# A change to a kernel

A Trainium2 kernel in Tile. Each change is traced through the code before it is run; then its result is given, and at the end why.

## The inputs

From the reference program:

~~~python
D_MODEL = 1024
BATCH = 1
SEQ = 256
DEPTH = 2
EPS = 1e-6
HEAD_DIM = 64
ATTN_PATTERNS = ((128, 1), (512, 4), (2048, 16))
N_ATTN_GROUPS = 3
HEADS_PER_GROUP = 8
N_ATTN_HEADS = N_ATTN_GROUPS * HEADS_PER_GROUP
ATTN_WIDTH = N_ATTN_HEADS * HEAD_DIM
ATTN_OUT_WIDTH = HEADS_PER_GROUP * HEAD_DIM
ROPE_THETA = 10000.0
SSD_WIDTH = 2 * D_MODEL
SSD_HEAD_DIM = 64
SSD_HEADS = SSD_WIDTH // SSD_HEAD_DIM
SSD_GROUPS = 8
SSD_HEADS_PER_GROUP = SSD_HEADS // SSD_GROUPS
SSD_STATE = 128
SSD_CHUNK = 128
SSD_CONV = 4
SSD_XBC_WIDTH = SSD_WIDTH + 2 * SSD_GROUPS * SSD_STATE
LRU_BLOCKS = 16
LRU_BLOCK_WIDTH = 80
LRU_WIDTH = LRU_BLOCKS * LRU_BLOCK_WIDTH
LRU_CONV = 4
LRU_C = 8.0
N_BRANCHES = 3
IN_SPLITS = (ATTN_WIDTH, ATTN_WIDTH, ATTN_WIDTH, SSD_WIDTH, SSD_XBC_WIDTH, SSD_HEADS,
             LRU_WIDTH, LRU_WIDTH, N_BRANCHES * D_MODEL)
IN_COLS = sum(IN_SPLITS)
MOE_GROUPS = 4
EXPERTS_PER_GROUP = 8
N_EXPERTS = MOE_GROUPS * EXPERTS_PER_GROUP
TOP_K = 2
~~~

The reference program's inputs, by name, type and shape:

~~~text
x: float32 [1, 256, 1024]
c: float32 [1, 1024]
positions: int32 [1, 256]
ada_w: float32 [2, 1024, 6144]
ada_b: float32 [2, 6144]
norm1_g: float32 [2, 1024]
norm2_g: float32 [2, 1024]
w_in: float32 [2, 1024, 16416]
ssd_conv_w: float32 [2, 4, 4096]
ssd_conv_b: float32 [2, 4096]
ssd_dt_bias: float32 [2, 32]
ssd_a_log: float32 [2, 32]
ssd_d: float32 [2, 32]
ssd_norm_g: float32 [2, 2048]
lru_conv_w: float32 [2, 4, 1280]
lru_conv_b: float32 [2, 1280]
lru_w_r: float32 [2, 16, 80, 80]
lru_b_r: float32 [2, 1280]
lru_w_i: float32 [2, 16, 80, 80]
lru_b_i: float32 [2, 1280]
lru_lambda: float32 [2, 1280]
w_br_attn: float32 [2, 512, 1024]
w_br_ssd: float32 [2, 2048, 1024]
w_br_lru: float32 [2, 1280, 1024]
w_out: float32 [2, 1024, 1024]
router_wg: float32 [2, 1024, 4]
router_bg: float32 [2, 4]
router_we: float32 [2, 1024, 4, 8]
router_be: float32 [2, 4, 8]
exp_w_gate: float32 [2, 32, 1024, 512]
exp_w_up: float32 [2, 32, 1024, 512]
exp_w_down: float32 [2, 32, 512, 1024]
final_g: float32 [1024]
~~~

## The kernel

This version passes the check below. Parts that the changes do not touch are left out, as marked.

~~~python
import math
from collections import deque
from contextlib import ExitStack, nullcontext
import numpy as np
import concourse.bass as bass
import concourse.tile as tile
from concourse import mybir
F32 = mybir.dt.float32
F32R = mybir.dt.float32r
I32 = mybir.dt.int32
AF = mybir.ActivationFunctionType
OP = mybir.AluOpType
AX = mybir.AxisListType
DEPTH = 2
EPS = 1e-6
NEG = -1e30
CAP = 64
N_PAGES, N_HALF = 42, 11
DENSE, BRANCH, OUT, MOE = (4, 8), (99, 9), (99, 4), (99, 0)
IF_AT, MOE_IF, MOE_CLAIM, MOE_LAST = 8, 6, 7, 3
LEAD, OUT_LEAD = 4, 3
Q0, K0, V0, Z0, X0, DT0, LG0, LX0, MG0 = 0, 1536, 3072, 4608, 6656, 10752, 10784, 12064, 13344
def _chunks():
    ch = []
    def put(kind, i, c0, n=512):
        ch.append((kind, i, [(c0, c0 + n)]))
# ... lines 27 to 51 left out
CHUNKS = _chunks()
CHUNK_W = [sum(hi - lo for lo, hi in pieces) for _, _, pieces in CHUNKS]
CHUNK_AT = [1024 * sum(CHUNK_W[:i]) for i in range(len(CHUNKS) + 1)]
def _straddles(i):
    return 0 < i < 10 and (128 * i) % 80 != 0
LRU_B = [0]
for _i in range(10):
    LRU_B.append(LRU_B[-1] + (4 if _straddles(_i) else 2))
_COLS = {}
# ... lines 61 to 65 left out
NCOL = _nc
MODC = _COLS["cw"][0]
_CONST = {}
# ... lines 69 to 71 left out
    def put(name, a):
        off = sum(p.shape[1] for p in parts)
        _CONST[name] = (off, off + a.shape[1])
        parts.append(np.ascontiguousarray(a, dtype=np.float32))
# ... lines 76 to 93 left out
CONSTS = _consts()
EARLY = _CONST["mask"][0]
def bc(ap, shape):
    return ap.to_broadcast(shape)
class Pages:
    def __init__(self, pool, n):
        self.pool, self.n, self.live, self.on_free = pool, n, 0, None
    def get(self, shape, dtype, name):
        assert self.live < self.n, name
        self.live += 1
        return self.pool.tile(shape, dtype, name=name, tag="page")
    def free(self, n=1):
        self.live -= n
        if self.on_free:
            self.on_free()
class Ring:
    def __init__(self, nc, pages, loads):
        self.nc, self.pages, self.loads = nc, pages, deque(loads)
        self.ready = deque()
        self.reserve = 0
        self.ahead = 8
        pages.on_free = self.pump
        self.on = False
    def start(self):
        self.on = True
        self.pump()
    def pump(self):
        while self.on and self.loads and len(self.ready) < self.ahead and self.pages.live < self.pages.n - self.reserve:
            self.issue()
    def issue(self):
        shape, src = self.loads.popleft()
        t = self.pages.get(shape, F32, "w")
        self.last = self.nc.sync.dma_start(t, src).ins
        self.ready.append(t)
    def take(self):
        if not self.ready:
            self.issue()
        t = self.ready.popleft()
        self.pump()
        return t
class Side:
    def __init__(self):
        self.clock, self.threads = 0, []
    def add(self, gen):
        self.threads.append([self.clock, gen])
    def tick(self, most=3):
        self.clock += 1
        n = 0
        for t in list(self.threads):
            if n >= most:
                break
            if t[0] <= self.clock:
                n += 1
                try:
                    t[0] = self.clock + next(t[1])
                except StopIteration:
                    self.threads.remove(t)
    def drain(self, keep=0):
        while len(self.threads) > keep:
            self.tick(99)
def trunk(tc, a, out):
    nc = tc.nc
    ctx = ExitStack()
    with ctx:
        cpool = ctx.enter_context(tc.tile_pool(name="const", bufs=1))
        small = ctx.enter_context(tc.tile_pool(name="small", bufs=1))
        ppool = ctx.enter_context(tc.tile_pool(name="pages", bufs=N_PAGES))
        psum = ctx.enter_context(tc.tile_pool(name="ps", bufs=1, space=bass.MemoryType.PSUM))
        Trunk(tc, nc, a, out, cpool, small, ppool, psum).run()
class Trunk:
    def __init__(self, tc, nc, a, out, cpool, small, ppool, psum):
        self.tc, self.nc, self.a, self.out = tc, nc, a, out
        self.cpool, self.small, self.psum = cpool, small, psum
        self.pages = Pages(ppool, N_PAGES)
        self.side = Side()
        self.table_op = None
    def const(self, name):
        lo, hi = _CONST[name]
        return self.cn[:, lo:hi]
    def col(self, l, name):
        lo, hi = _COLS[name]
        if lo < MODC:
            return self.modc[:, l, lo:hi]
        assert l == self.cols_of
        return self.cols[:, lo - MODC:hi - MODC]
    def k(self, shape, name, bufs=2, dtype=F32):
        return self.small.tile(shape, dtype, name=name, tag=name, bufs=bufs)
    def half(self, shape, name, dtype=F32):
        return self.small.tile(shape, dtype, name=name, tag="half", bufs=N_HALF)
    def warm(self, f, after):
        t = self.k([128, 1], "warm", 1)
        self.act(t, after, f, scale=0.0)
    def pm(self):
        t = self.psum.tile([128, 512], F32, name="pm", tag="pm", bufs=4)
        return t
    def ps(self):
        t = self.psum.tile([128, 512], F32, name="pside", tag="pside", bufs=4)
        return t
    def after(self, ins):
        return self.tc.issue_after(ins) if ins else nullcontext()
    def mm(self, o, l, r, start=True, stop=True):
        return self.nc.tensor.matmul(o, l, r, start=start, stop=stop, skip_group_check=True)
    def mm3(self, o, lh, ll, rh, rl, start, stop):
        self.mm(o, lh, rh, start, False)
        self.mm(o, lh, rl, False, False)
        self.mm(o, ll, rh, False, stop)
    def tr(self, o, i):
        self.nc.tensor.transpose(o, i, self.ident)
    def act(self, o, i, f, chain=False, **kw):
        if not chain and f in (AF.Copy, AF.Identity, AF.Square):
            self.nc.scalar.activation(out=o, in_=i, func=f, **kw)
            return
        with self.after(self.table_op):
            self.table_op = self.nc.scalar.activation(out=o, in_=i, func=f, **kw).ins
    def copy(self, o, i):
        self.nc.scalar.activation(out=o, in_=i, func=AF.Copy)
    def tt(self, o, x, y, op):
        self.nc.vector.tensor_tensor(out=o, in0=x, in1=y, op=op)
    def ts(self, o, x, s1, op0, s2=None, op1=None):
        if op1 is None:
            self.nc.vector.tensor_scalar(o, x, s1, None, op0=op0)
        else:
            self.nc.vector.tensor_scalar(o, x, s1, s2, op0=op0, op1=op1)
    def stt(self, o, x, s, y, op0, op1):
        self.nc.vector.scalar_tensor_tensor(out=o, in0=x, scalar=s, in1=y, op0=op0, op1=op1)
    def rmax(self, o, x):
        self.nc.vector.tensor_reduce(out=o, in_=x, axis=AX.X, op=OP.max)
    def rsum(self, o, x):
        self.nc.vector.tensor_reduce(out=o, in_=x, axis=AX.X, op=OP.add)
    def split_act(self, hi, lo, src):
        self.copy(hi, src)
        self.tt(lo, src, hi.bitcast(F32), OP.subtract)
    def run(self):
        nc, a = self.nc, self.a
        self.cn = self.cpool.tile([128, CONSTS.shape[1]], F32, name="cn")
        self.modc = self.cpool.tile([128, DEPTH, MODC], F32, name="modc")
        self.x = [self.pages.get([128, 1024], F32, f"x{b}") for b in range(2)]
        cT = self.cpool.tile([128, 8], F32, name="cT")
        pos = self.cpool.tile([128, 2], I32, name="pos")
        nc.scalar.dma_start(cT, a["c"])
        for b in range(2):
            nc.scalar.dma_start(self.x[b], a["x"][b * 128:(b + 1) * 128])
        nc.scalar.dma_start(self.modc, a["modc"])
        nc.scalar.dma_start(self.cn[:, 0:EARLY], a["consts"][:, 0:EARLY])
        nc.gpsimd.dma_start(pos, a["positions"])
        self.load_cols(0)
        self.ident = self.const("ident")
        self.eps = self.cpool.tile([128, 1], F32, name="eps")
        nc.vector.memset(self.eps, EPS)
        self.ler = self.cpool.tile([128, 128], F32R, name="ler")
        self.oner = self.cpool.tile([128, 1], F32R, name="oner")
        self.gtr = self.cpool.tile([128, 128], F32R, name="gtr")
        self.acol = [self.cpool.tile([128, 32], F32, name=f"acol{l}") for l in range(DEPTH)]
        ca = self.k([128, 8], "ca", 1)
        self.act(ca, cT, AF.Silu)
        self.c32 = self.cpool.tile([128, 8, 32], F32, name="c32")
        self.ca = ca
        jobs = self.jobs = [self.layer_jobs(l) for l in range(DEPTH)]
        loads = []
        for l in range(DEPTH):
            for phase in jobs[l]:
                loads += [j.loads[q] for j, q in phase if q is not None]
            loads += self.expert_loads(l)
        self.ring = Ring(nc, self.pages, loads)
        self.dense_claim()
        self.ring.reserve, self.ring.ahead = 6, 99
        self.ring.start()
        with self.after(self.ring.last):
            nc.sync.dma_start(self.cn[:, EARLY:], a["consts"][:, EARLY:])
        self.pos_in = pos
        for l in range(DEPTH):
            self.layer(l, jobs[l])
        self.final()
    def load_cols(self, l):
        self.cols = self.k([128, NCOL - MODC], "cols", 1)
        self.rows = self.k([128, 100], "rows", 1)
        self.nc.gpsimd.dma_start(self.cols, self.a["cols"][l])
        self.nc.gpsimd.dma_start(self.rows, self.a["rows"][l])
        self.cols_of = l
    def rope_tables(self, pos):
        nc = self.nc
        pf = self.k([128, 2], "pf", 1)
        nc.vector.tensor_copy(pf, pos)
        self.cos = self.cpool.tile([128, 2, 32], F32, name="cos")
        self.sin = self.cpool.tile([128, 2, 32], F32, name="sin")
        self.nsin = self.cpool.tile([128, 2, 32], F32, name="nsin")
        t = self.half([128, 2, 2, 32], "ang")
        ang, kk = t[:, 0], t[:, 1]
        for b in range(2):
            self.ts(ang[:, b], self.const("freq"), pf[:, b:b + 1], OP.mult)
        big = 12582912.0
        self.ts(kk, ang, 1.0 / (2 * math.pi), OP.mult, big, OP.add)
        self.ts(kk, kk, big, OP.subtract)
        c1 = 6.28125
        c2 = 0.0019350051879882812
        c3 = 2 * math.pi - c1 - c2
        for c in (c1, c2, c3):
            self.stt(ang, kk, -c, ang, OP.mult, OP.add)
        self.ts(ang, ang, math.pi - 1e-6, OP.min, -(math.pi - 1e-6), OP.max)
        self.act(self.sin, ang, AF.Sin)
        self.stt(kk, ang, -1.0, ang, OP.mult, OP.max)
        self.ts(kk, kk, -1.0, OP.mult, math.pi / 2, OP.add)
        self.act(self.cos, kk, AF.Sin)
        self.ts(self.nsin, self.sin, -1.0, OP.mult)
    def ada_job(self, l, n, kind, i):
        return Job(self, "ada", [([128, 2, 512], self.a["ada_w"][l, n, q]) for q in range(4)], (l, n, kind, i))
    def gate_page(self, l, i):
        g = self.gate[l, i] = self.pages.get([128, 1024], F32, "gate")
        src = self.a["ada_b"][l:l + 1, (2 + 3 * i) * 1024:(3 + 3 * i) * 1024]
        self.nc.gpsimd.dma_start(g, bass.AP(tensor=src.tensor, offset=src.offset, ap=[[0, 128], [1, 1024]]))
    def spread(self, p, row, start=True):
        self.mm(p, self.const("le")[0:1], row, start, True)
    def ada_finish(self, job):
        l, n, kind, i = job.arg
        co = self.half([128, 512], "cond")
        p = job.banks[0] if kind == "c" and l == self.l == 0 and i < 16 else self.ps()
        if kind == "g":
            self.copy(co, job.banks[0])
# ... lines 312 to 314 left out
            o = g[:, (i % 2) * 512:(i % 2) * 512 + 512]
            self.mm(p, bc(self.const("sel"), [128, 128]), co)
            self.tt(o, p, o, OP.add)
            return
        self.nc.vector.transpose(out=co, in_=job.banks[0])
        for b in range(4):
            self.mm(p[32 * b:32 * b + 32, 0:4], self.const("fold"), co.rearrange("p (t b r) -> p b t r", t=4, b=4)[:, b, :, 0])
        o = self.acol[l][:, i:i + 4]
        bias = {0: "bsc1", 8: "bsh1", 16: "bsc2", 24: "bsh2"}[i - i % 8]
        b = self.col(l, bias)[:, i % 8:i % 8 + 4]
        self.tt(o, p[:, 0:4], b, OP.add)
        if i < 8 or 16 <= i < 24:
            g = self.col(l, "n1" if i < 8 else "n2")[:, i % 8:i % 8 + 4]
            self.stt(o, o, 1.0, g, OP.add, OP.mult)
    def rstd(self, o, ss, n):
        self.act(o, ss, AF.Sqrt, scale=1.0 / n, bias=self.eps)
        self.nc.vector.reciprocal(o, o)
    def square(self, b, n, ss, junk):
        self.act(junk, self.x[b][:, 512 * n:512 * n + 512], AF.Square, accum_out=ss[:, n:n + 1])
        if n == 0:
            self.ts(ss[:, 0:1], ss[:, 0:1], 1.0 / 1024, OP.mult, EPS, OP.add)
    def rms(self, ss):
        r = self.k([128, 1], "rs", 4)
        self.act(r, ss[:, 1:2], AF.Sqrt, scale=1.0 / 1024, bias=ss[:, 0:1])
        self.nc.vector.reciprocal(r, r)
        return r
    def norm(self, b, junk):
        ss = self.k([128, 2], "ss", 4)
        for n in range(2):
            self.square(b, n, ss, junk[:, 512 * n:512 * n + 512])
        return self.rms(ss)
    def dense_claim(self):
        self.hT, self.hh, self.hl = [[self.pages.get([128, 4, 256], d, n) for h in range(2)]
                                     for n, d in (("hT", F32), ("hh", F32R), ("hl", F32R))]
    def dense_norm(self, l):
        self.dg = []
        for b in range(2):
            d = self.half([128, 128], "dg")
            self.ts(d, self.ident, self.norm(b, self.hh[b].rearrange("p k t -> p (k t)")), OP.mult)
            self.dg.append(d)
    def dense_x(self, h):
        for kp in (2 * h, 2 * h + 1):
            p = self.ps().rearrange("p (k t) -> p k t", k=2)
            for k in range(2):
                kc = 2 * kp + k
                for b in range(2):
                    self.mm(p[:, k, b * 128:(b + 1) * 128], self.x[b][:, kc * 128:(kc + 1) * 128], self.dg[b])
            self.dense_xT[kp] = p
    def dense_T(self, l, h):
        for i in range(2):
            s = slice(2 * i, 2 * i + 2)
            self.modulate(l, 0, 2 * h + i, self.dense_xT[2 * h + i])
            self.split_act(self.hh[h][:, s], self.hl[h][:, s], self.hT[h][:, s])
            self.prepare_to(2 * h + i + 1 if l else i + 1)
        self.pages.free()
    def modulate(self, l, which, kp, p):
        gs = self.acol[l][:, 16 * which:16 * which + 8]
        sh = self.acol[l][:, 16 * which + 8:16 * which + 16]
        for k in range(2):
            kc = 2 * kp + k
            o = self.hT[kc // 4][:, kc % 4]
            if k:
                self.act(o, p[:, k], AF.Identity, scale=gs[:, kc:kc + 1], bias=sh[:, kc:kc + 1])
            else:
                self.ts(o, p[:, k], gs[:, kc:kc + 1], OP.mult, sh[:, kc:kc + 1], OP.add)
    def x_T(self, kp, xn):
        p = self.ps().rearrange("p (k t) -> p k t", k=2)
        for k in range(2):
            kc = 2 * kp + k
            for b in range(2):
                self.tr(p[:, k, b * 128:(b + 1) * 128], xn[b][:, kc * 128:(kc + 1) * 128])
        return p
    def router_start(self, l):
        gs, sh = self.acol[l][:, 16:24], self.acol[l][:, 24:32]
        wr = self.k([128, 8, 36], "wr", 1)
        self.nc.gpsimd.dma_start(wr, self.a["w_router"][l])
        yield 1
        p = self.ps()
        for kc in range(8):
            self.mm(p[:, 0:36], bc(sh[:, kc:kc + 1], [128, 128]), wr[:, kc], kc == 0, kc == 7)
        self.rbias = self.k([128, 36], "rbias", 1)
        self.tt(self.rbias, p[:, 0:36], self.rows[:, 64:100], OP.add)
        self.tt(wr, wr, bc(gs[:, :, None], [128, 8, 36]), OP.mult)
        self.wr = wr
    def logits(self, n):
        if n == 0:
            self.lbank = self.pm()
        for kp in (2 * n, 2 * n + 1):
            p = self.x_T(kp, self.x)
            o = self.half([128, 2, 256], "xT")
            self.copy(o[:, 0], p[:, 0])
            self.nc.vector.tensor_copy(o[:, 1], p[:, 1])
            for k in range(2):
                kc = 2 * kp + k
                for b in range(2):
                    self.mm(self.lbank[:, b * 36:b * 36 + 36], o[:, k, b * 128:(b + 1) * 128], self.wr[:, kc], kc + b == 0, kc == 7)
    def layer_jobs(self, l):
# ... lines 412 to 418 left out
        for ci, (kind, i, _) in enumerate(CHUNKS):
            w = CHUNK_W[ci]
            at = a["w_in"][l:l + 1, CHUNK_AT[ci]:CHUNK_AT[ci + 1]].rearrange("o (q p k n) -> (o q) p k n", q=4, p=128, k=2)
            main.append(Job(self, "tok" if kind in "qkvm" else "feat", [([128, 2, w], at[q]) for q in range(4)], (l, kind, i), w))
            if ci == (2, 0)[l]:
                main.append(Job(self, "dt", [([128, 8, 32], a["w_dt"][l])], (l,)))
            if kind == "m":
                n, b = i
                lo, hi = {1: (0, 8), 0: (8, 10), 2: (10, 15)}[b]
                main.append(Job(self, "branch", [([128, 2, 512], a["w_br"][l, n, q]) for q in range(lo, hi)], (l, n, b)))
            if kind == "lg" and i == 1:
                main.append(Job(self, "lru", [([128, LRU_B[2 * q + 2] - LRU_B[2 * q], 128],
                                               a["lru_w"][l][:, LRU_B[2 * q]:LRU_B[2 * q + 2]]) for q in range(5)], (l,)))
            if ci >= (2, 0)[l] and extra:
                main.append(extra.pop(0))
            if kind in ("lx", "lxg", "lg") and gates:
                main.append(gates.pop(0))
        assert not extra and not gates
        loads = []
        for h in range(2):
            for n in range(2):
                loads += [([128, 2, 512], a["w_out"][l, n, 2 * h + q]) for q in range(2)]
        main.append(Job(self, "out", loads, (l,)))
        seq = [(j, q) for j in main for q in range(len(j.loads))]
        if l:
            return [seq]
        c = [[(j, q) for q in range(4)] for j in [self.ada_job(0, n, "c", i) for i, n in ((0, 2), (8, 0), (4, 3), (12, 1))]]
        B, C, X = ([(j, q) for q in range(4)] for j in (main[0], main[1], main[2]))
        return [c[0] + c[1][:3] + [(lambda: self.dense_x(0), None)] + c[1][3:],
                B[:2] + C[:1] + c[2] + c[3][:1] + [(lambda: self.dense_x(1), None)] + c[3][1:] + C[1:2] + X[:2],
                B[2:] + C[2:] + X[2:] + seq[12:]]
    def first_part(self, phases):
        l = 0
        self.dense_norm(l)
        self.nc.vector.tensor_copy(self.c32, bc(self.ca[:, :, None], [128, 8, 32]))
        self.rope_tables(self.pos_in)
        self.nc.vector.tensor_copy(self.ler, self.const("le"))
        self.nc.vector.tensor_copy(self.gtr, self.const("gt"))
        self.nc.vector.tensor_copy(self.oner, self.const("ones"))
        self.begin(phases[0])
        self.go_on()
        self.ring.ahead, self.ring.reserve = DENSE
        self.begin(phases[1], 0)
        self.dense_T(l, 0)
        self.go_on()
    def layer(self, l, phases):
        self.l = l
        self.dense_xT = {}
        self.layer_start(l)
        if l == 0:
            self.gate = {}
            E = mybir.EngineType
            with self.tc.manual_schedule(engines={E.PE, E.Activation, E.DVE, E.Pool}):
                self.first_part(phases)
        else:
            self.dense_norm(l)
            for h in range(2):
                self.dense_x(h)
        if l == 0:
            self.begin(phases[-1], 0)
        self.ring.ahead, self.ring.reserve = DENSE
        for h in range(1 - l, 2):
            self.dense_T(l, h)
        self.go_on()
        self.moe(l)
    def begin(self, jobs, lead=LEAD):
        self.seq, self.split_to = jobs, 0
        self.prepare_to(lead)
    def prepare_to(self, n):
        while self.split_to < min(n, len(self.seq)):
            j, q = self.seq[self.split_to]
            if q is not None:
                j.prepare(q)
            self.split_to += 1
    def go_on(self):
        pend = None
        for i, (j, q) in enumerate(self.seq):
            if q is None:
                j()
                continue
            if q == 0 and j.kind == "tok" and j.arg[1] == "m" and j.arg[2][1] != 1:
                self.ring.ahead, self.ring.reserve = BRANCH
            if j.kind == "out":
                self.ring.ahead, self.ring.reserve = OUT
                if q == 0:
                    self.xnh, self.xnl = [[self.pages.get([128, 1024], F32R, n) for b in range(2)] for n in ("xnh", "xnl")]
            self.prepare_to(i + (OUT_LEAD if j.kind == "out" else LEAD) + 1)
            j.product(q)
            if pend is not None:
                pend.finish()
                pend = None
            if q == len(j.loads) - 1:
                pend = j
            self.side.tick()
        if pend is not None:
            pend.finish()
        self.side.drain()
    def softplus(self, o, x, n):
        t = self.half([128, 4, n], "sp")
        u, s, q, p = (t[:, i] for i in range(4))
        self.stt(u, x, -1.0, x, OP.mult, OP.max)
        self.act(u, u, AF.Exp, scale=-1.0)
        self.ts(s, u, 2.0, OP.add)
        self.nc.vector.reciprocal(s, s)
        self.tt(s, s, u, OP.mult)
        self.tt(q, s, s, OP.mult)
        self.ts(p, q, 1.0 / 17, OP.mult)
        for c in (15, 13, 11, 9, 7, 5, 3):
            self.stt(p, p, 1.0 / c, q, OP.add, OP.mult)
        self.stt(p, p, 1.0, s, OP.add, OP.mult)
        self.ts(u, x, 0.0, OP.max)
        self.stt(o, p, 2.0, u, OP.mult, OP.add)
    def layer_start(self, l):
        self.xbc, self.yT, self.merged, self.rot = {}, {}, {}, {}
        self.lx, self.lg, self.vt = {}, {}, {}
        self.attn_left = 4
        self.ssd_done, self.rz = 0, None
        self.dt = None
    def dt_start(self, l, bank):
        t = self.half([128, 256], "dtT")
        self.copy(t, bank[:, 0:256])
        self.side.add(self.dt_part(l, t))
    def dt_part(self, l, dT):
        yield 1
        p = self.ps()
        for b in range(2):
            self.mm(p[:, b * 32:b * 32 + 32], dT[:, b * 128:(b + 1) * 128], self.const("fold"))
        xin = self.k([128, 74], "sp_x", 1)
        rows = self.rows
        for b in range(2):
            self.tt(xin[:, b * 32:b * 32 + 32], p[:, b * 32:b * 32 + 32], rows[:, 0:32], OP.add)
        self.ts(xin[:, 64:74], self.col(l, "lam"), -1.0, OP.mult)
        sp = self.k([128, 74], "sp_o", 2)
        self.softplus(sp, xin, 74)
        dt = sp[:, 0:64].rearrange("p (b h) -> p b h", b=2)
        self.k8 = self.k([128, 2, 10], "k8", 2)
        self.ts(self.k8[:, 0], sp[:, 64:74], 8.0, OP.mult)
        self.ts(self.k8[:, 1], sp[:, 64:74], -8.0, OP.mult)
        na = self.k([128, 32], "na", 1)
        self.act(na, rows[:, 32:64], AF.Exp)
        av = self.av = self.k([128, 2, 32], "av", 2)
        for b in range(2):
            self.stt(av[:, b], dt[:, b], -1.0, na, OP.mult, OP.mult)
        self.avp = self.k([128, 2, 2, 32], "avp", 2, F32R)
        self.split_act(self.avp[:, 0], self.avp[:, 1], av)
        yield 3
        p = self.ps()
        self.mm(p[:, 0:32], self.const("gt"), av[:, 0])
        self.dec = self.k([128, 32], "dec", 2)
        self.act(self.dec, p[:, 0:32], AF.Exp)
        self.dt = dt
    def chunk_done(self, job):
        l, kind, i = job.arg
        B = job.banks
        if kind in ("B", "C", "X"):
            page = self.pages.get([128, 4, 256], F32, "xbc" + kind)
            t0 = {"B": 16 + 4 * i, "C": 24 + 4 * i, "X": 4 * i}[kind]
            for t in range(4):
                self.conv(page[:, t], B[t // 2][:, (t % 2) * 256:(t % 2) * 256 + 256],
                          self.col(l, "cw")[:, (t0 + t) * 4:(t0 + t) * 4 + 4], self.col(l, "cb")[:, t0 + t:t0 + t + 1])
            self.act(page, page, AF.Silu)
            self.xbc[kind, i] = page
            if kind == "X" and i % 2:
                s = i // 2
# ... lines 583 to 622 left out
    def conv(self, o, src, w, b):
        self.act(o, src, AF.Identity, scale=w[:, 3:4], bias=b)
        for s in (1, 2, 3):
            self.stt(o[:, s:], src[:, :256 - s], w[:, 3 - s:4 - s], o[:, s:], OP.mult, OP.add)
    def rope(self, src, b):
        o = self.half([128, 6, 2, 32], "rot")
        t = self.half([128, 6, 2, 32], "rott")
        s4 = src[:, 0:384].rearrange("p (e h f) -> p e h f", e=2, h=6)
        self.tt(o.rearrange("p h e f -> p e h f"), s4, bc(self.cos[:, b][:, None, None, :], [128, 2, 6, 32]), OP.mult)
        self.tt(t[:, :, 0], s4[:, 1], bc(self.nsin[:, b][:, None, :], [128, 6, 32]), OP.mult)
        self.tt(t[:, :, 1], s4[:, 0], bc(self.sin[:, b][:, None, :], [128, 6, 32]), OP.mult)
        self.tt(o, o, t, OP.add)
        return o
    def attn_pair(self, l, hp):
        yield 1
        T = {}
# ... lines 639 to 652 left out
        sl = [slice(64 * j, 64 * j + 64) for j in range(2)]
# ... lines 654 to 661 left out
        for gs in ((0, 1), (2,)):
# ... lines 663 to 674 left out
        P = [[Pa[:, j], Pb[j]] for j in range(2)]
# ... lines 676 to 685 left out
        py = self.ps()
# ... lines 687 to 701 left out
        hi, lo = self.rot[0]
# ... lines 703 to 707 left out
    def ssd_groups(self, l, groups):
        yield 1
        while self.dt is None:
            yield 1
        for g in groups:
            yield from self.ssd_group(l, g)
        self.pages.free(2)
    def ssd_group(self, l, g):
        Bt = self.xbc["B", g // 4][:, g % 4]
        Ct = self.xbc["C", g // 4][:, g % 4]
        X = self.xbc["X", g // 2]
# ... lines 719 to 721 left out
        R = []
# ... lines 723 to 726 left out
        L = self.pages.get([128, 2, 4, 128], F32, "L")
        D = self.pages.get([128, 1024], F32, "D")
# ... lines 729 to 749 left out
        E = D[:, 768:1024].rearrange("p (j t) -> p j t", j=2)
# ... lines 751 to 783 left out
        hi = self.pages.get([128, 4, 256], F32R, "yzh")
        lo = self.pages.get([128, 4, 256], F32R, "yzl")
# ... lines 786 to 808 left out
    def third(self, u, name, dtype=F32):
        return self.pages.get([128, 4, 256], dtype, name) if u < 2 else self.half([128, 2, 256], name, dtype)
# ... lines 811 to 814 left out
        def x(i):
            return self.lx[i // 4][:, i % 4]
        def done(i):
            p = self.lp.pop(i)
            r, ig = self.lr[i // 4][:, i % 4], self.li[i // 4][:, i % 4]
            self.act(r, p[:, 0], AF.Sigmoid, bias=self.col(l, "lbr")[:, i:i + 1])
            self.act(ig, p[:, 1], AF.Sigmoid, bias=self.col(l, "lbi")[:, i:i + 1])
            self.act(self.lt[i // 4][:, i % 4], r, AF.Tanh, scale=self.k8[:, 0, i:i + 1])
            self.tt(ig, ig, x(i), OP.mult)
# ... lines 824 to 874 left out
    def wait(self, b):
        while b not in self.yT:
            self.side.tick(99)
        return self.yT[b]
    def branch_done(self, job):
        l, n, b = job.arg
        B = job.banks
# ... lines 882 to 911 left out
    def out_half(self, job, n):
        g = self.gate[job.arg[0], 0]
        sl = slice(512 * n, 512 * n + 512)
        for b in range(2):
            t = self.half([128, 512], "ot")
            self.tt(t, job.banks[2 * n + b], g[:, sl], OP.mult)
            self.tt(self.x[b][:, sl], self.x[b][:, sl], t, OP.add)
        if n == 0:
            self.ss = [self.k([128, 2], "ss", 4) for b in range(2)]
        for b in range(2):
            self.square(b, n, self.ss[b], self.half([128, 512], "sq"))
        self.logits(n)
    def out_done(self, job):
        self.out_half(job, 1)
        self.pages.free(5)
    def expert_loads(self, l):
        a, out = self.a, []
        for i in range(16):
            for w, nq in (("exp_g", 4), ("exp_u", 4), ("exp_d", 4)):
                for q in range(nq):
                    for e in (2 * i, 2 * i + 1):
                        out.append(([128, 2, 512], a[w][l, e, q]))
        return out
    def route(self, l, r):
        nc = self.nc
        R = self.half([128, 8, 64], "route")
# ... lines 938 to 942 left out
        for o, lo, hi in ((gl, 0, 4), (le.rearrange("p b g e -> p b (g e)"), 4, 36)):
# ... lines 944 to 952 left out
        def first_max(o, x, mx, wts, r, n):
            t = self.k([128, r, 1], f"rfm{r}", 2)
            self.rmax(mx, x)
            yield
            self.tt(o, x, bc(mx, [128, r, n]), OP.is_equal)
            yield
            self.tt(o, o, bc(wts[:, None, :], [128, r, n]), OP.mult)
            yield
            self.rmax(t, o)
            yield
            self.tt(o, o, bc(t, [128, r, n]), OP.is_equal)
            yield
        def experts():
            yield from first_max(o1, le, m1, self.const("w8"), 8, 8)
            self.stt(lx, o1, -3e38, le, OP.mult, OP.add)
            yield
            yield from first_max(o2, lx, m2, self.const("w8"), 8, 8)
        def groups():
            yield from first_max(oh, gl, m, self.const("w4"), 2, 4)
            self.tt(eg, gl, bc(m, [128, 2, 4]), OP.subtract)
            yield
            self.act(eg, eg, AF.Exp)
            yield
            self.rsum(pg, eg)
            yield
# ... lines 978 to 983 left out
        A = self.k([128, 2, 4, 8], "rA", 1, F32R)
# ... lines 985 to 988 left out
        ones = bc(self.oner, [128, 128])
# ... lines 990 to 1004 left out
        self.tt(w2, w1, e4, OP.mult)
        r8 = lambda ap: bc(ap.rearrange("p b g -> p (b g)")[:, :, None], [128, 8, 8])
        self.tt(o1, o1, r8(w1), OP.mult)
        self.tt(o2, o2, r8(w2), OP.mult)
# ... lines 1009 to 1012 left out
        def rest():
            self.stt(self.wo, self.pos, float(CAP) + 0.5, W, OP.is_gt, OP.mult)
            self.rmax(mf, p3[:, 0:32])
            nc.vector.tensor_copy(self.most, mf)
        return rest
    def moe(self, l):
        nc, ring, pages = self.nc, self.ring, self.pages
        r = []
        for b in range(2):
            r.append(self.rms(self.ss[b]))
        for b in range(2):
            self.act(self.xnh[b], self.x[b], AF.Copy, True, scale=r[b])
            self.stt(self.xnl[b], self.x[b], r[b], self.xnh[b].bitcast(F32), OP.mult, OP.subtract)
        self.warm(AF.Exp, r[1])
        rest = self.route(l, r)
        acol = self.acol[l]
        gs, sh = acol[:, 16:24], acol[:, 24:32]
        g2 = self.gate[l, 1]
        st = {}
        def gather(j):
            S = self.half([128, 2, 4, 64], "S", F32R)
            for b in range(2):
                self.tt(S[:, b], bc(self.const("slot")[:, None, :], [128, 4, 64]),
                        bc(self.pos[:, b, 4 * j:4 * j + 4][:, :, None], [128, 4, 64]), OP.is_equal)
            for kp in range(4):
                p = self.ps().rearrange("p (k s) -> p k s", k=2)
                for k in range(2):
                    kc = 2 * kp + k
                    for i, (b, part) in enumerate([(b, part) for b in range(2) for part in (self.xnh, self.xnl)]):
                        self.mm(p[:, k], part[b][:, kc * 128:(kc + 1) * 128], S[:, b].rearrange("p e s -> p (e s)"), i == 0, i == 3)
                for k in range(2):
                    kc = 2 * kp + k
                    o = xe[kc // 4][:, kc % 4]
                    if k % 2:
                        self.act(o, p[:, k], AF.Identity, scale=gs[:, kc:kc + 1], bias=sh[:, kc:kc + 1])
                    else:
                        self.ts(o, p[:, k], gs[:, kc:kc + 1], OP.mult, sh[:, kc:kc + 1], OP.add)
            st[j] = [xe, S]
        def ways_back(j):
# ... lines 1052 to 1056 left out
            ST = self.half([128, 2, 2, 128], "ST", F32R)
            nc.vector.tensor_copy(ST.rearrange("p i b t -> p (i b t)"), p)
            p = self.ps()
            for i in range(2):
# ... lines 1061 to 1064 left out
            ws = self.k([128, 2], "ws", 3)
            nc.vector.tensor_copy(ws, p[:, 0:2])
            st[j] = (st[j][0], ST, ws)
        def up_part(i):
# ... lines 1069 to 1071 left out
            for w in range(2):
                p = self.pm()
                for q in range(4):
                    wa, wb = ring.take(), ring.take()
                    for k in range(2):
                        kc = 2 * q + k
                        for e, wt in ((0, wa), (1, wb)):
                            self.mm(p[64 * e:64 * e + 64], xe[kc // 4][:, kc % 4, s0 + 64 * e:s0 + 64 * e + 64], wt[:, k], kc == 0, kc == 7)
                    pages.free(2)
                pb.append(p)
            av = self.half([128, 512], "ea")
            self.act(av, pb[0], AF.Silu)
            self.tt(av, av, pb[1], OP.mult)
            return av
        def turn(av):
            p = self.ps()
            for k in range(4):
                self.tr(p[:, k * 128:(k + 1) * 128], av[:, k * 128:(k + 1) * 128])
            aT = self.half([128, 4, 128], "eaT")
            self.copy(aT.rearrange("p k s -> p (k s)"), p)
            return aT
        def down_part(i, aT, last=False):
            yh, yl = ye
            ws = st[i // 2][2][:, i % 2:i % 2 + 1]
            for n in range(2):
                p = self.pm()
                for q in range(2):
                    wa, wb = ring.take(), ring.take()
                    for k in range(2):
                        kc = 2 * q + k
                        for e, wt in ((0, wa), (1, wb)):
                            self.mm(p[64 * e:64 * e + 64], aT[:, kc, 64 * e:64 * e + 64], wt[:, k], kc == 0, kc == 3)
                    pages.free(2)
                sl = slice(512 * n, 512 * n + 512)
                yt = self.half([128, 512], "yt")
                self.stt(yt, p, ws, g2[:, sl], OP.mult, OP.mult)
                self.split_act(yh[:, sl], yl[:, sl], yt)
                if last:
                    combine(i, n)
        def combine(i, n):
            ST = st[i // 2][1]
            sl = slice(512 * n, 512 * n + 512)
            for b in range(2):
                p = self.ps()
                self.mm(p, ST[:, i % 2, b], ye[0][:, sl], True, False)
                self.mm(p, ST[:, i % 2, b], ye[1][:, sl], False, True)
                self.tt(self.x[b][:, sl], self.x[b][:, sl], p, OP.add)
        xe = [pages.get([128, 4, 256], F32, "xe") for h in range(2)]
        ye = [pages.get([128, 1024], F32R, n) for n in ("yeh", "yel")]
        gather(0)
        ring.ahead, ring.reserve = MOE
        ring.pump()
        rest()
        for i in range(16):
            if i == IF_AT - 1:
                ring.reserve = MOE_IF
            if i == IF_AT:
                self.table_op = None
                self.overflow(l)
                self.table_op = None
                ring.reserve = MOE[1]
            if i == 13:
                ring.reserve = MOE_CLAIM
            av = up_part(i)
            if i == 15:
                self.warm(AF.Sqrt, av[:, 0:1])
            if i:
# ... lines 1139 to 1143 left out
            elif i + 1 < 16:
                gather(i // 2 + 1)
            if i == 14 and l + 1 == DEPTH:
                self.final_gain()
            if i == 14 and l + 1 < DEPTH:
                self.dense_claim()
            if i == 14:
                ring.reserve = MOE_LAST
            if i == 2 and l + 1 < DEPTH:
                self.load_cols(l + 1)
            down_part(i, aT, i == 15)
            if i == 15 and l + 1 < DEPTH:
                self.begin(self.jobs[l + 1][-1], 2)
        pages.free(9)
    def overflow(self, l):
        nc, tc, a = self.nc, self.tc, self.a
        flag = nc.values_load(self.most[0:1, 0:1], min_val=0, max_val=256)
        with tc.If(flag > CAP):
            hT = self.hT = [self.pages.get([128, 4, 256], F32, "hT") for h in range(2)]
            ow = [self.pages.get([128, 2, 512], F32, "ow") for q in range(4)]
            for kp in range(4):
                p = self.ps().rearrange("p (k t) -> p k t", k=2)
                for k in range(2):
                    fs = slice((2 * kp + k) * 128, (2 * kp + k) * 128 + 128)
                    for b in range(2):
                        for i, part in enumerate((self.xnh, self.xnl)):
                            self.mm(p[:, k, b * 128:(b + 1) * 128], part[b][:, fs].bitcast(F32), self.ident, i == 0, i == 1)
                self.modulate(l, 1, kp, p)
            with tc.For_i(0, 32, 1) as e:
                self.table_op = None
                pw = {}
                for w in ("exp_g", "exp_u"):
                    pw[w] = [self.pm(), self.pm()]
                    for q in range(4):
                        t = ow[q]
                        nc.sync.dma_start(t, a[w][l, bass.ds(e, 1), q].rearrange("o p k n -> (o p) k n"))
                        for k in range(2):
                            kc = 2 * q + k
                            for b in range(2):
                                self.mm(pw[w][b], hT[kc // 4][:, kc % 4, b * 128:(b + 1) * 128], t[:, k], kc == 0, kc == 7)
                aT = []
                for b in range(2):
                    av = self.half([128, 512], "oa")
                    self.act(av, pw["exp_g"][b], AF.Silu)
                    self.tt(av, av, pw["exp_u"][b], OP.mult)
                    p = self.ps()
                    for k in range(4):
                        self.tr(p[:, k * 128:(k + 1) * 128], av[:, k * 128:(k + 1) * 128])
                    t = self.half([128, 4, 128], "oaT")
                    self.copy(t.rearrange("p k s -> p (k s)"), p)
                    aT.append(t)
                for n in range(2):
                    pd = [self.pm(), self.pm()]
                    for q in range(2):
                        t = ow[2 * n + q]
                        nc.sync.dma_start(t, a["exp_d"][l, bass.ds(e, 1), 2 * n + q].rearrange("o p k n -> (o p) k n"))
                        for k in range(2):
                            kc = 2 * q + k
                            for b in range(2):
                                self.mm(pd[b], aT[b][:, kc], t[:, k], kc == 0, kc == 3)
                    sl = slice(512 * n, 512 * n + 512)
                    for b in range(2):
                        t = self.half([128, 512], "oy")
                        self.tt(t, pd[b], self.gate[l, 1][:, sl], OP.mult)
                        self.stt(self.x[b][:, sl], t, self.wo[:, b, bass.ds(e, 1)], self.x[b][:, sl], OP.mult, OP.add)
            self.pages.free(6)
    def final_gain(self):
        fg = self.fg = self.pages.get([128, 1024], F32, "fg")
        self.nc.gpsimd.dma_start(fg[0:1], self.a["final_g"])
        for n in range(2):
            p, sl = self.ps(), slice(512 * n, 512 * n + 512)
            self.spread(p, fg[0:1, sl])
            self.copy(fg[:, sl], p)
    def final(self):
        nc, fg = self.nc, self.fg
        for b in range(2):
            o = self.pages.get([128, 1024], F32, "o")
            r = self.norm(b, o)
            for n in range(2):
                sl = slice(512 * n, 512 * n + 512)
                self.stt(o[:, sl], self.x[b][:, sl], r, fg[:, sl], OP.mult, OP.mult)
                nc.sync.dma_start(self.out[b * 128:(b + 1) * 128, sl], o[:, sl])
class Job:
    def __init__(self, T, kind, loads, arg, width=512):
        self.T, self.kind, self.loads, self.arg, self.width = T, kind, loads, arg, width
        self.hl = {}
    def prepare(self, q):
        T = self.T
        w = T.ring.take()
        if self.kind in ("ada", "lru", "dt"):
            self.hl[q] = w
            return
        shape = self.loads[q][0]
        hi = T.pages.get(shape, F32R, "wh")
        lo = T.pages.get(shape, F32R, "wl")
        T.copy(hi, w)
        eng = T.nc.gpsimd if q % 2 and self.kind == "feat" and self.arg[1] in ("B", "C", "X") else T.nc.vector
        eng.tensor_tensor(out=lo, in0=w, in1=hi.bitcast(F32), op=OP.subtract)
        T.pages.free()
        self.hl[q] = (hi, lo)
    def product(self, q):
        T, nq = self.T, len(self.loads)
        if self.kind == "lru":
            T.lru_gates(self.arg[0], q, self.hl.pop(q))
            T.pages.free()
            return
        if self.kind == "ada":
            if q == 0:
                self.banks = [T.ps() if self.arg[0] == T.l == 0 and self.arg[2] == "c" and self.arg[3] < 16 else T.pm()]
            p, w = self.banks[0], self.hl[q]
            for k in range(2):
                kc = 2 * q + k
                r, j = divmod(kc, 4)
                T.mm(p[32 * j:32 * j + 32], T.c32[:, kc], w[:, k], r == 0, r == 1)
            T.pages.free()
            return
        if self.kind == "dt":
            p, w = T.ps(), self.hl.pop(q)
            for kc in range(8):
                r, j = divmod(kc, 4)
                for i, h in enumerate((T.hh, T.hl)):
                    T.mm(p[32 * j:32 * j + 32, 0:256], w[:, kc], h[kc // 4][:, kc % 4].bitcast(F32), r + i == 0, r + i == 2)
            T.pages.free()
            T.dt_start(self.arg[0], p)
            return
        hi, lo = self.hl.pop(q)
        if self.kind == "feat":
            if q == 0:
                self.banks = [T.ps(), T.ps()] if self.arg == (0, "X", 0) else [T.pm(), T.pm()]
            for t in range(4):
                o = self.banks[t // 2][:, (t % 2) * 256:(t % 2) * 256 + 256]
                for k in range(2):
                    kc = 2 * q + k
                    hh, hl = T.hh[kc // 4][:, kc % 4], T.hl[kc // 4][:, kc % 4]
                    ts = slice(t * 128, t * 128 + 128)
                    T.mm3(o, hi[:, k, ts], lo[:, k, ts], hh, hl, kc == 0 and t % 2 == 0, kc == 7)
        elif self.kind == "out":
            if q == 0:
                self.banks = []
            if q in (0, 2):
                self.banks += [T.pm() if q == 0 else T.ps() for _ in range(2)]
            h, n, k0 = q // 4, (q // 2) % 2, q % 2
            yh, yl = T.wait(3 + h)
            for b in range(2):
                bs = slice(b * 128, b * 128 + 128)
                for k in range(2):
                    kc = 2 * k0 + k
                    T.mm3(self.banks[2 * n + b], yh[0][:, kc, bs], yl[0][:, kc, bs], hi[:, k], lo[:, k],
                          h == 0 and kc == 0, h == 1 and kc == 3)
            if q == 6:
                T.out_half(self, 0)
        else:
            if q == 0:
                self.banks = [T.pm(), T.pm()]
            for b in range(2):
                bs = slice(b * 128, b * 128 + 128)
                for k in range(2):
                    kc = 2 * q + k
                    if self.kind == "tok":
                        yh, yl = T.hh, T.hl
                    else:
                        yh, yl = T.wait(self.arg[2])
                    T.mm3(self.banks[b][:, 0:self.width], yh[kc // 4][:, kc % 4, bs], yl[kc // 4][:, kc % 4, bs], hi[:, k], lo[:, k],
                          kc == 0, kc == 2 * nq - 1)
        T.pages.free(2)
    def finish(self):
        T = self.T
        if self.kind in ("lru", "dt"):
            return
        {"ada": T.ada_finish, "tok": T.chunk_done, "feat": T.chunk_done, "branch": T.branch_done,
         "out": T.out_done}[self.kind](self)
def _tiles(w, rows, n):
    lead = w.shape[:-2]
    k = len(lead)
    w = w.reshape(lead + (rows // 256, 2, 128, n, 512))
    return np.ascontiguousarray(w.transpose(tuple(range(k)) + (k + 3, k, k + 2, k + 1, k + 4)))
def lay_out(inp):
    L = DEPTH
    f = {k: np.asarray(v) for k, v in inp.items()}
    def cols(v):
        return v.reshape(L, -1, 128).transpose(0, 2, 1)
# ... lines 1325 to 1344 left out
        at, before = slice(128 * i, 128 * i + 128), slice(128 * i - 128, 128 * i)
# ... lines 1346 to 1373 left out
def kernel(**inputs):
# ... lines 1375 to 1378 left out
    for name, arr in lay_out(inputs).items():
        arrays[f"in_{name}_dram"] = arr
        args[name] = nc.dram_tensor(f"in_{name}_dram", arr.shape, mybir.dt.from_np(arr.dtype), kind="ExternalInput").ap()
    out = nc.dram_tensor("out_0_dram", (256, 1024), F32, kind="ExternalOutput").ap()
# ... lines 1383 to 1387 left out
~~~

## The check

Each version is built for the chip and then run in the instruction-level simulator with its race detector on. The run must end, and the outputs must be finite and agree with the reference within bounds. A version can fail by a data race, a semaphore race, a deadlock, NaN or inf, wrong values, a read of memory that it has not written, or a refusal by the build. The simulator fills memory that was never written with NaN and refuses most reads of bytes that still belong to an earlier tile. Tile gives a tile its slot at its first write; tiles of one tag take their slots in the order in which the code first writes them, while other ready work may be reordered; a deadlock over slots is found when the kernel is built.

## Change 1, to the kernel above

~~~diff
--- before.py
+++ after.py
@@ -231,10 +231,10 @@
         cT = self.cpool.tile([128, 8], F32, name="cT")
         pos = self.cpool.tile([128, 2], I32, name="pos")
         nc.scalar.dma_start(cT, a["c"])
+        nc.scalar.dma_start(self.cn[:, 0:EARLY], a["consts"][:, 0:EARLY])
         for b in range(2):
             nc.scalar.dma_start(self.x[b], a["x"][b * 128:(b + 1) * 128])
         nc.scalar.dma_start(self.modc, a["modc"])
-        nc.scalar.dma_start(self.cn[:, 0:EARLY], a["consts"][:, 0:EARLY])
         nc.gpsimd.dma_start(pos, a["positions"])
         self.load_cols(0)
         self.ident = self.const("ident")
@@ -360,12 +360,38 @@
                 for b in range(2):
                     self.mm(p[:, k, b * 128:(b + 1) * 128], self.x[b][:, kc * 128:(kc + 1) * 128], self.dg[b])
             self.dense_xT[kp] = p
+    def dense_late(self, n):
+        if n == 0:
+            self.ssn = [self.k([128, 2], "ss", 4) for b in range(2)]
+        for b in range(2):
+            self.square(b, n, self.ssn[b], self.hh[b].rearrange("p k t -> p (k t)")[:, 512 * n:512 * n + 512])
+        for kp in (2 * n, 2 * n + 1):
+            self.late_xT[kp] = self.x_T(kp, self.x)
+    def dense_scale(self):
+        p = self.ps()
+        for b in range(2):
+            d = self.half([128, 128], "dg")
+            self.ts(d, self.ident, self.rms(self.ssn[b]), OP.mult)
+            self.mm(p[:, b * 128:(b + 1) * 128], bc(self.const("ones"), [128, 128]), d)
+        self.rt = self.half([128, 256], "rt")
+        self.nc.vector.tensor_copy(self.rt, p[:, 0:256])
+    def dense_T_late(self, l, h):
+        gs, sh = self.acol[l][:, 0:8], self.acol[l][:, 8:16]
+        for i in range(2):
+            for k in range(2):
+                kc = 4 * h + 2 * i + k
+                t, hi, lo = (page[h][:, kc % 4] for page in (self.hT, self.hh, self.hl))
+                self.stt(t, self.late_xT[2 * h + i][:, k], gs[:, kc:kc + 1], self.rt, OP.mult, OP.mult)
+                self.act(hi, t, AF.Identity, bias=sh[:, kc:kc + 1])
+                self.stt(lo, t, sh[:, kc:kc + 1], hi.bitcast(F32), OP.add, OP.subtract)
+            self.prepare_to(2 * h + i + 1)
+        self.pages.free()
     def dense_T(self, l, h):
         for i in range(2):
             s = slice(2 * i, 2 * i + 2)
             self.modulate(l, 0, 2 * h + i, self.dense_xT[2 * h + i])
             self.split_act(self.hh[h][:, s], self.hl[h][:, s], self.hT[h][:, s])
-            self.prepare_to(2 * h + i + 1 if l else i + 1)
+            self.prepare_to(i + 1)
         self.pages.free()
     def modulate(self, l, which, kp, p):
         gs = self.acol[l][:, 16 * which:16 * which + 8]
@@ -449,8 +475,8 @@
                 B[2:] + C[2:] + X[2:] + seq[12:]]
     def first_part(self, phases):
         l = 0
+        self.nc.vector.tensor_copy(self.c32, bc(self.ca[:, :, None], [128, 8, 32]))
         self.dense_norm(l)
-        self.nc.vector.tensor_copy(self.c32, bc(self.ca[:, :, None], [128, 8, 32]))
         self.rope_tables(self.pos_in)
         self.nc.vector.tensor_copy(self.ler, self.const("le"))
         self.nc.vector.tensor_copy(self.gtr, self.const("gt"))
@@ -471,14 +497,15 @@
             with self.tc.manual_schedule(engines={E.PE, E.Activation, E.DVE, E.Pool}):
                 self.first_part(phases)
         else:
-            self.dense_norm(l)
-            for h in range(2):
-                self.dense_x(h)
+            self.dense_scale()
         if l == 0:
             self.begin(phases[-1], 0)
         self.ring.ahead, self.ring.reserve = DENSE
-        for h in range(1 - l, 2):
-            self.dense_T(l, h)
+        if l == 0:
+            self.dense_T(l, 1)
+        else:
+            for h in range(2):
+                self.dense_T_late(l, h)
         self.go_on()
         self.moe(l)
     def begin(self, jobs, lead=LEAD):
@@ -1108,6 +1135,12 @@
                 self.split_act(yh[:, sl], yl[:, sl], yt)
                 if last:
                     combine(i, n)
+                    if l + 1 < DEPTH:
+                        if n == 0:
+                            self.late_xT = {}
+                        self.dense_late(n)
+                    else:
+                        self.final_half(n)
         def combine(i, n):
             ST = st[i // 2][1]
             sl = slice(512 * n, 512 * n + 512)
@@ -1214,15 +1247,25 @@
             p, sl = self.ps(), slice(512 * n, 512 * n + 512)
             self.spread(p, fg[0:1, sl])
             self.copy(fg[:, sl], p)
+    def final_half(self, n):
+        if n == 0:
+            self.o = [self.pages.get([128, 1024], F32, "o") for b in range(2)]
+            self.ssn = [self.k([128, 2], "ss", 4) for b in range(2)]
+        sl = slice(512 * n, 512 * n + 512)
+        for b in range(2):
+            self.square(b, n, self.ssn[b], self.half([128, 512], "sq"))
+        for b in range(2):
+            self.tt(self.o[b][:, sl], self.x[b][:, sl], self.fg[:, sl], OP.mult)
     def final(self):
-        nc, fg = self.nc, self.fg
-        for b in range(2):
-            o = self.pages.get([128, 1024], F32, "o")
-            r = self.norm(b, o)
+        for b in range(2):
+            r = self.rms(self.ssn[b])
             for n in range(2):
-                sl = slice(512 * n, 512 * n + 512)
-                self.stt(o[:, sl], self.x[b][:, sl], r, fg[:, sl], OP.mult, OP.mult)
-                nc.sync.dma_start(self.out[b * 128:(b + 1) * 128, sl], o[:, sl])
+                o = self.o[b][:, 512 * n:512 * n + 512]
+                if b:
+                    self.ts(o, o, r, OP.mult)
+                else:
+                    self.act(o, o, AF.Copy, scale=r)
+                self.nc.sync.dma_start(self.out[b * 128:(b + 1) * 128, 512 * n:512 * n + 512], o)
 class Job:
     def __init__(self, T, kind, loads, arg, width=512):
         self.T, self.kind, self.loads, self.arg, self.width = T, kind, loads, arg, width
~~~

### Trace

1. The hunks, in order.
- `run`: the early `cn` load moves ahead of the `x` and `modc` loads on the scalar queue.
- New `dense_late`, `dense_scale`, `dense_T_late`: tags `ss` (4 slots), `rs` (4), `half` (11), PSUM tag `pside` (4), pages `hT`, `hh`, `hl`.
- `dense_T`: `prepare_to(i + 1)` always.
- `first_part`: the `c32` copy moves ahead of `dense_norm`.
- `layer`: for l = 1, `dense_scale` and `dense_T_late` replace `dense_norm`, `dense_x`, `dense_T`.
- `down_part`: after `combine(15, n)`, a call to `dense_late(n)` or `final_half(n)`.
- `final_half`, `final`: two `o` pages taken inside `moe`, gain applied first, `r` afterwards.

2. The two reorderings and `dense_T`. The DMAs write different tiles, and Tile makes each reader wait for the load of what it reads. The `c32` copy reads `ca`, written by `self.act(ca, cT, AF.Silu)` in `run`. `dense_T` is now called only with l = 0, where the old expression already gave `i + 1`. No value changes.

3. The `pside` slots at the end of layer 0, in write order. `down_part(15, aT, True)` takes its own bank from `pm`, a separate tag.
- n = 0: `combine(15, 0)` writes A0, A1, each released after `self.tt(self.x[b][:, sl], self.x[b][:, sl], p, OP.add)`.
- `dense_late(0)`: `x_T(0)` and `x_T(1)` write T0, T1. Their only readers are in `dense_T_late`, so both stay held. Held: 2.
- n = 1: `combine(15, 1)` writes A2, A3, released after their adds. Peak: 4 of 4.
- `dense_late(1)`: `x_T(2)` and `x_T(3)` write T2, T3, which transpose `x[b][:, 512:1024]` after those adds. Held: T0, T1, T2, T3, all 4 slots.

4. Does anything between release one? `self.begin(self.jobs[l + 1][-1], 2)` prepares two loads through `Job.prepare`, which uses pages only. `pages.free(9)` is a Python count. `layer(1)` runs `layer_start`, which allocates nothing, and then `self.dense_scale()`, whose first line is `p = self.ps()`. That is a fifth `pside` tile, P, first written by `self.mm(p[:, b * 128:(b + 1) * 128], bc(self.const("ones"), [128, 128]), d)`.

5. Can P obtain a slot? It is written after T0 to T3 in the code, and tiles of one tag are first written in code order, so P cannot go ahead of T2 or T3. A slot frees only when some T has been fully read. The readers of every T are `self.stt(t, self.late_xT[2 * h + i][:, k], gs[:, kc:kc + 1], self.rt, OP.mult, OP.mult)`. Each reads `self.rt`, written by `self.nc.vector.tensor_copy(self.rt, p[:, 0:256])`, which reads P. So P waits for a slot, every slot waits for the `stt`, the `stt` waits for `rt`, and `rt` waits for P. In the old code the four `dense_x` tiles also filled the tag, but the scale came through `dg` in SBUF and `modulate` needed no fifth bank. `ps()` has `bufs=4` and `x_T` takes a whole bank per call, so the count stands. The cycle is closed on every schedule: a deadlock over slots, found at build.

6. Data flow of the new path, had the slot existed. `d` is `ident` scaled per partition by `r`, a diagonal. A ones matrix as the stationary operand gives out[m, t] = r[t] on every partition, so `rt[:, b*128 + t]` is the factor of token t of block b. That matches the column layout `p[:, k, b * 128:(b + 1) * 128]` of `x_T`. The second matmul has `start=True` and clears written-bits of the bank only; the Trainium skill, "PSUM — Partial Sum Buffer", states that the data stay, and nothing accumulates here. Then t = xT·gs·rt, hi = t + sh rounded to `F32R`, lo = (t + sh) − hi, the same quantity as `modulate` with `split_act`. For h = 0, i = 0: kc 0, 1 from T0; for h = 1, i = 1: kc 6, 7 from T3, page index `kc % 4` = 2, 3. The indices are consistent.

7. Operand legality. The first `stt` has one PSUM tensor input, with `rt` in SBUF and `gs` a pointer scalar, within the limit of one PSUM tensor input that the same page gives for VectorE. `bc(self.const("ones"), [128, 128])` needs `ones` to be one column; it is copied into `oner` of shape [128, 1], which fits. The width itself is set in `_consts`, left out.

8. First writes under new names. `dense_late` uses `self.hh[b]` as scratch; `dense_claim()` at i = 14 has already taken the new pages. The squares are overwritten by `hi` later, and Tile orders the two writes. `late_xT` is created at n = 0 before use. `acol[1][:, 0:16]` comes from the `extra` jobs, whose list in `layer_jobs` is left out. `ssn` takes two `ss` tiles while the two of `out_half` were last read by `rms` at the top of `moe`: 4 slots suffice. In `square`, column 0 is scaled at n = 0 and column 1 filled at n = 1, as `rms` expects.

9. The final path, l = 1. `fg` is filled by `final_gain()` at i = 14, before `final_half(0)` reads it. `o` = x·fg per half, after `combine(15, n)` has finished that half, then scaled by `r` in place. Pages: two `o` are taken before `pages.free(9)`. With `MOE_LAST` = 3 and no loads left after the last expert, `live` holds `x`, `xe`, `ye`, `xnh`, `xnl`, gate, `fg` and at most 8 weight pages at n = 0 (4 of the 8 `exp_d` pages freed, 4 waiting), far under 42. The assertion in `get` holds. `AF.Copy` with a pointer scale appears with a per-token `r` of shape [128, 1], on token partitions, which is the right axis for `o`.

10. Weighing. The arithmetic, indices and final path hold. The one fault is certain: four `pside` tiles held by `late_xT`, and a fifth in `dense_scale` on which all their readers depend. It is met while the kernel is built, before any simulation. A builder refusal of some operand during tracing would come earlier, but steps 7 and 9 found none in the printed lines. The forecast is a deadlock.

Verdict before the run: it deadlocks (chance of passing: 3 in 100).

### Result

The version deadlocked.

~~~text
DeadlockException: Deadlock detected!
Tile pside_9290 (needed by I-9296, InstMatmult from kernel.py::195) is waiting for a slot of tag 'pside' (without tag= or offset=, a tile's tag is its name) of pool 'ps' (bufs=4); all of that tag's slots are held by pside_9217, pside_9222, pside_9258, pside_9263.
If the tiles on a line above must be live at the same time, raise bufs= for their tag or give some of them another tag.
  line 1426, in kernel: with tile.TileContext(nc) as tc:
~~~

## Trying a fix

Steps 3 to 5 found it: `pside_9290` is `dense_scale`'s bank, and the holders `pside_9217`, `pside_9222`, `pside_9258` and `pside_9263` are the four `late_xT` banks of `bufs=4`. The repair can supply a bank outside that tag; `pm`, idle between the layers, has one.

~~~diff
--- before.py
+++ after.py
@@ -369,5 +369,5 @@
             self.late_xT[kp] = self.x_T(kp, self.x)
     def dense_scale(self):
-        p = self.ps()
+        p = self.pm()
         for b in range(2):
             d = self.half([128, 128], "dg")
~~~

The last `pm` banks before `dense_scale` belong to `down_part(15)`, whose `yt` reads do not depend on `rt`. The new bank can therefore be written, `rt` follows, and the four `late_xT` banks drain. PSUM stays at eight banks, and the next `pm` tiles come in `go_on`. The remaining risk is a second fault in the late path or in `final` that the deadlock hid, such as a refused operand; the printed lines show none. Chance of passing: 88 in 100.

The patched version passed the check.

The patched version passed, with the race detector on; it was not run on a chip. The one-line patch cures the fault and gives up no part of the change. The run confirms the hunks together, and none was tested alone. Another place to mend would be the code order: the scale's tile written before the last `x_T` tile could use `pside`, as the copy into `rt` would then free it; that order was not run.

## Why change 1 failed

The rule that decides the case comes from the message and the code: tiles of one tag that must be live together cannot outnumber `bufs`, and here the fifth tile's value is needed before any of the four can be released. Before the change the four `dense_x` tiles also filled the tag, but the scale came through `self.dg` in SBUF, and `modulate` read them without a further `pside` tile.

On a chip. The build stops while the instructions are being ordered, so no program exists and nothing reaches a chip.

The trace in hindsight. Step 5 decided it, on the count of steps 3 and 4. The patched version, one line apart, settles the doubts of steps 6 to 9: operand legality, the width of `ones`, the page assertion and the final path. Step 7 (`_consts`) and step 8 (the `extra` jobs) rested on left-out lines, as did the page total of step 9.

To carry over. When a change keeps tiles alive until a later phase, count the live tiles of that tag against `bufs` at the first write of each further tile of the tag. Check whether the readers that would release them depend, directly or through other tiles, on the newly requested tile.
